# A change to a kernel

A Trainium2 kernel in raw Bass for eight cores. Each change is traced through the code before it is run; then its result is given, and at the end why.

## The inputs

From the reference program:

~~~python
D_MODEL = 1024
BATCH = 8
SEQ = 2048
DEPTH = 2
DEC_BATCH = 128
DEC_SEQ = 8
PAST_LEN = 16384
PAGE_SIZE = 128
N_MIXERS = 2
POOL_WINDOWS = (2, 4, 8, 16)
N_POOL_GROUPS = len(POOL_WINDOWS)
POOL_GROUP = D_MODEL // N_POOL_GROUPS
POOL_BUF = max(POOL_WINDOWS) - 1
CHUNK = 128
D_SGU = D_MODEL
N_SGU_GROUPS = 4
SGU_GROUP = D_SGU // N_SGU_GROUPS
D_FF = 4 * D_MODEL
EPS = 1e-6
N_POOL_LAYERS = (DEPTH + 1) // 2
N_SGU_LAYERS = DEPTH // 2
kernel_name = "pool_sgu_hybrid_decode_step"
def setup_inputs(seed: int = 0) -> dict:
    key = jax.random.key(seed)
    ks = jax.random.split(key, 24)
    f32 = jnp.float32
    nrm = lambda k, s, scale: jax.random.normal(k, s, f32) * scale
    return {
        "x_prompt": nrm(ks[0], (BATCH, SEQ, D_MODEL), 1.0),
        "x_sample": nrm(ks[1], (DEC_BATCH, DEC_SEQ, D_MODEL), 1.0),
        "c_prompt": nrm(ks[2], (BATCH, D_MODEL), 1.0),
        "c_sample": nrm(ks[3], (DEC_BATCH, D_MODEL), 1.0),
        "state_pool": nrm(ks[4], (N_POOL_LAYERS, DEC_BATCH, POOL_BUF, D_MODEL), 1.0),
        "norm_g": 1.0 + nrm(ks[5], (DEPTH, 2, D_MODEL), 0.05),
        "w_ada": nrm(ks[6], (DEPTH, D_MODEL, 6 * D_MODEL), 0.5 * D_MODEL ** -0.5),
        "b_ada": nrm(ks[7], (DEPTH, 6 * D_MODEL), 0.01),
        "w_pool": nrm(ks[8], (N_POOL_LAYERS, N_POOL_GROUPS, POOL_GROUP, POOL_GROUP), POOL_GROUP ** -0.5),
        "pool_scale": 1.0 + nrm(ks[9], (N_POOL_LAYERS, D_MODEL), 0.05),
        "sgu_w_in": nrm(ks[10], (N_SGU_LAYERS, D_MODEL, 2 * D_SGU), D_MODEL ** -0.5),
        "sgu_b_in": nrm(ks[11], (N_SGU_LAYERS, 2 * D_SGU), 0.01),
        "sgu_ln_g": 1.0 + nrm(ks[12], (N_SGU_LAYERS, D_SGU), 0.05),
        "sgu_ln_b": nrm(ks[13], (N_SGU_LAYERS, D_SGU), 0.01),
        "sgu_w_sp": nrm(ks[14], (N_SGU_LAYERS, N_SGU_GROUPS, CHUNK, CHUNK), CHUNK ** -0.5),
        "sgu_b_sp": 1.0 + nrm(ks[15], (N_SGU_LAYERS, N_SGU_GROUPS, CHUNK), 0.05),
        "sgu_w_out": nrm(ks[16], (N_SGU_LAYERS, D_SGU, D_MODEL), D_SGU ** -0.5),
        "mlp_w1": nrm(ks[17], (DEPTH, D_MODEL, D_FF), D_MODEL ** -0.5),
        "mlp_w2": nrm(ks[18], (DEPTH, D_FF, D_MODEL), D_FF ** -0.5),
        "final_g": 1.0 + nrm(ks[19], (D_MODEL,), 0.05),
    }
~~~

## The kernel

This version passes the check below. Parts that the changes do not touch are left out, as marked.

~~~python
import numpy as np
import concourse.bass as bass
import concourse.mybir as mybir
from concourse.bass_utils import run_bass_kernel_spmd
F32 = mybir.dt.float32
BF16 = mybir.dt.bfloat16
ALU = mybir.AluOpType
AF = mybir.ActivationFunctionType
D = 1024
NDC = 8
TP = 2048
TS = 128
T = TP + TS
NSEQ = 17
DFF = 4096
EPS = 1e-6
GR = [(0, 384), (384, 512), (896, 512), (1408, 384), (1792, 384)]
HW = T + 16 * len(GR)
SC = 2128
NRING = 6
NSQ = 9
GS = 5
RING = [(("ada", 0, 2), 0), (("ada", 0, 3), 1), (("wpool", 0, 0), 2), (("ada", 0, 4), 3), (("ada", 0, 5), 4),
# ... lines 24 to 34 left out
PIECES = [k for (k, s) in RING]
SLOT = dict(RING)
def pack_pieces(w_ada, w_pool, w_in, w_out, w1, w2):
    out = np.zeros((len(PIECES), 128, 4096), np.float32)
    src = {"ada": lambda l, a: w_ada[l][:, a * 512:(a + 1) * 512], "w1": lambda l, a: w1[l][:, a * 512:(a + 1) * 512],
           "w2": lambda l, a: w2[l][a * 512:(a + 1) * 512, :], "inu": lambda l, a: w_in[:, a * 512:(a + 1) * 512],
           "inv": lambda l, a: w_in[:, D + a * 512:D + (a + 1) * 512], "out": lambda l, a: w_out[:, a * 512:(a + 1) * 512],
           "wpool": lambda l, a: w_pool.reshape(1024, 256)}
    for i, (w, l, a) in enumerate(PIECES):
        blk = src[w](l, a)
        k = blk.shape[0] // 128
        m = blk.reshape(k, 128, blk.shape[1]).transpose(1, 0, 2).reshape(128, -1)
        out[i, :, 0:m.shape[1]] = m
    return out
class Signal:
    def __init__(self, nc, name, book, step=1):
        self.h = nc.alloc_semaphore(name)
        self.name = name
        self.book = book
        self.step = step
        self.n = 0
    def up(self, *key):
        self.n += self.step
        self.book[(self.name,) + key] = self.n
        return self.h
    def at(self, *key):
        if self.book["counted"]:
            return self.book[(self.name,) + key]
        return self.book.get((self.name,) + key, 1)
def last_reader(key):
    w, l, a = key
    if w == "ada":
        return ("ada", l, a)
    if w in ("w1", "w2"):
        g = GS if (l, a) == (0, 0) else 4
        return ("up", l, a, g, 3) if w == "w1" else ("dn", l, a, g, 7)
    if w == "inv":
        return ("gv", 4, 2, a)
    return ({"inu": "gu", "out": "ot"}[w], 4, a * 4 + 3)
def weave(na, nb):
    j = 0
    for i in range(na):
        yield 0, i
        while j < nb and (j + 1) * na <= (i + 1) * nb:
            yield 1, j
            j += 1
def steps(l):
    return [(b, g) for b in range(8) for g in ((4, 1, 2, 0, 3) if l == 1 and b == 7 else range(5))]
ASLOT = {}
# ... lines 84 to 88 left out
def build(book):
    nc = bass.Bass("TRN2", target_bir_lowering=False)
    def din(name, shape):
        return nc.dram_tensor(name, list(shape), F32, kind="ExternalInput")
    def dout(name, shape):
        return nc.dram_tensor(name, list(shape), F32, kind="ExternalOutput")
# ... lines 95 to 112 left out
    def sb(name, shape, dt):
        return nc.alloc_sbuf_tensor(name, list(shape), dt)
# ... lines 115 to 133 left out
    ps = [nc.alloc_psum_tensor("ps%d" % i, [128, 512], F32).ap() for i in range(8)]
    arb = arf.bitcast(BF16)
    sqf = sqt.bitcast(F32)
    def arF(lo, n):
        return arf[:, lo // 4:lo // 4 + n]
    def arB(lo, n):
        return arb[:, lo // 2:lo // 2 + n]
    def bcast(ap, *dims):
        return bass.AP(ap.tensor, ap.offset, [list(ap.ap[0])] + [list(d) for d in dims])
    V0, BIAS, WSPO, BINV, STMP = 16384, 24576, 28672, 30720, 32768
    bias = arF(BIAS, 1024).rearrange("p (c t) -> p c t", t=128)
    wsp = arB(WSPO, 1024).rearrange("p (g k t) -> p g k t", g=4, k=2)
    binv = arB(BINV, 1024)
    PSZ = 528 * 4 * 2
    WW, HH, H3, DS = V0, V0 + 4096, V0 + 9984, V0 + 14080
    GX = 6144
    VN, VPS, VBU, VFG, VBA, VLG, VLB, VCT, VRV, VCW = 0, 32, 40, 48, 56, 152, 160, 168, 304, 368
    def vcol(c, n=1):
        return vecs[:, c:c + n]
    def mod_bc(l, v, dc0, ndc):
        base = modT[:, l, v, dc0, 1:2]
        if ndc == 1:
            return bcast(base, [1, 16], [0, 8])
        return bcast(base, [NSEQ, ndc], [1, 16], [0, 8])
    def mcol(l, v, dc):
        return modT[:, l, v, dc, 0:1]
    def hb(g):
        return GR[g][0] + 16 * (g + 1)
    def pv(key, b):
        return ring[SLOT[key]].rearrange("p (a b) -> p a b", b=b)
    def pool_w(kind, k):
        return ring[3].rearrange("p (q a b) -> p q a b", q=2, b=256)[:, kind, k, :]
    def poolsum(g):
        o2 = V0 + (g % 2) * 2 * PSZ
        o4 = o2 + PSZ
        return arB(o2, 4 * 528).rearrange("p (c t) -> p c t", t=528), arB(o4, 4 * 528).rearrange("p (c t) -> p c t", t=528)
    def ubuf(g):
        n = GR[g][1]
        return arB(8192 * (g % 2), 8 * n).rearrange("p (f t) -> p f t", t=n)
    def hidden(l, b, g):
        n = GR[min(g, 4)][1]
        return arB(4096 * ASLOT[l, b, g], 4 * n).rearrange("p (f t) -> p f t", t=n)
    def up_cols(l, b, g):
        if (l, b) == (0, 0) and g >= 4:
            return (hb(4), 256, 0) if g == 4 else (SC, 128, 256)
        return hb(g), GR[g][1], 0
    def cols(tag):
        if tag == "ms":
            return TP, 128
        if tag == "f3":
            return GR[3][0], 256
        if tag == "fr":
            return GR[3][0] + 256, 128
        if tag == "m4":
            return GR[4][0], 256
        return GR[int(tag[1])]
    SUMMED = ("g0", "g1", "g2", "g3", "n0", "g4", "n1", "n2", "f4", "f1")
    INBANK = SUMMED + ("f2", "f0", "f3", "fr")
    SHARED = {"f2": (6, 7), "f0": (4, 5, 6, 7)}
    RBUF = {"p0": 0, "p1": 1, "m0": 0, "p2": 1, "m1": 0, "m2": 1, "p3": 0, "p4": 1, "m3": 0, "m4": 1, "ms": 0,
            "n3": 1, "n4": 0, "f2": 1, "f0": 0}
    ACCUM = {t: i % 4 for i, t in enumerate(SUMMED)}
    NORMBANK = 7
    def sig(name):
        return Signal(nc, name, book)
    def dma(name):
        return Signal(nc, name, book, 16)
# ... lines 201 to 206 left out
    tail_out, last_out, new_out, y_out = dma("tail_out"), dma("last_out"), dma("new_out"), dma("y_out")
    v_out = {"P": dma("vP_out"), "S": dma("vS_out")}
    acc = sig("acc")
    silu_d = sig("silu_done")
# ... lines 211 to 236 left out
    vn_d = sig("v_normed")
    mixb_d = sig("mix_biased")
    uv_d = sig("uv_done")
    vo_d = sig("v_scaled")
# ... lines 241 to 244 left out
    def tensor(pe):
        held = [None] * 8
        turn, nturn = [0], [7]
        def bank(b, freed, *key):
            if held[b] is not None:
                was, k = held[b]
                pe.wait_ge(was.h, was.at(*k))
            held[b] = (freed, key)
            return ps[b]
        def next_bank(name, freed, *key):
            b = turn[0]
            turn[0] = (b + 1) % nturn[0]
            book[("bank",) + name] = b
            return bank(b, freed, *key)
        def need_piece(key):
            s = ring_in[SLOT[key]]
            pe.wait_ge(s.h, s.at(key))
        def stat(tag):
            t0, n = cols(tag)
            last = z_d if tag in INBANK else ln_d
            if tag in ("f1", "f0"):
                book[("bank", "st", tag)] = 6
                p = bank(6, y_d, tag, 3 if tag == "f0" else 7)
            elif tag in ("f3", "fr"):
                p = next_bank(("st", tag), y_d, tag, 7)
            elif tag[0] == "f":
                p = bank(NORMBANK, y_d, tag, max(d for d in range(8) if d not in SHARED.get(tag, ())))
            elif tag in INBANK:
                p = bank(NORMBANK, smod_d, "root") if tag == "g4" else bank(NORMBANK, z_d, tag, 3)
            else:
                p = bank(NORMBANK, last, tag)
            if tag in SUMMED:
                pe.wait_ge(add_d.h, add_d.at(tag, 7))
                pe.matmul(p[:, 0:n], ones, sqt[:, 4096:4096 + n], start=True, stop=True).then_inc(acc.up("st", tag), 1)
                return
            if tag == "p0":
                pe.wait_ge(const_d.h, const_d.at("ones"))
            for dc in range(NDC):
                pe.wait_ge(sq_d.h, sq_d.at(tag, dc))
                si = book.get(("sq", tag, dc), 0)
                ins = pe.matmul(p[:, 0:n], ones, sqt[:, si * 512:si * 512 + n], start=(dc == 0), stop=(dc == 7))
            ins.then_inc(acc.up("st", tag), 1)
        def ada(l, a):
            key = ("ada", l, a)
            p = next_bank(key, mod_d, l, a, "sum")
            need_piece(key)
            if (l, a) == (0, 2):
                pe.wait_ge(silu_d.h, silu_d.at("c"))
            for jj in range(4):
                for dc in range(NDC):
                    ins = pe.matmul(p[:, jj * 32:jj * 32 + NSEQ], pv(key, 512)[:, dc, jj * 128:(jj + 1) * 128], siluT[:, dc, :],
                                    start=(dc == 0), stop=(dc == 7))
            ins.then_inc(acc.up(*key), 1)
        def busy(k):
            b = turn[0]
            turn[0] = (b + 1) % 7
            if held[b] is not None:
                was, kk = held[b]
                pe.wait_ge(was.h, was.at(*kk))
            held[b] = None
            for _ in range(k):
                pe.matmul(ps[b], ones, bcast(ones, [0, 4], [1, 128]), start=True, stop=True)
# ... lines 307 to 345 left out
        def up(l, b, g, fc):
            key = ("w1", l, b)
            c0, n, a0 = up_cols(l, b, g)
            p = next_bank(("up", l, b, g, fc), relu_d, l, b, g, fc)
            if fc == 0:
                need_piece(key)
                if b == 0 and g == GS:
                    pe.wait_ge(smod_d.h, smod_d.at(0, 1, 2))
                elif b == 0 and l == 1 and g == 4:
                    pe.wait_ge(smod_d.h, smod_d.at(1, 1, 2))
            for dc in range(NDC):
                if b == 0 and fc == 0 and g < GS:
                    if l == 0 and dc % 2:
                        pe.wait_ge(affv_d.h, affv_d.at("m%d" % g, dc))
                    else:
                        pe.wait_ge(affa_d.h, affa_d.at("mn"[l] + "%d" % g, dc))
                ins = pe.matmul(p[:, 0:n], pv(key, 512)[:, dc, fc * 128:(fc + 1) * 128], hT[:, dc, c0:c0 + n],
                                start=(dc == 0), stop=(dc == 7))
            ins.then_inc(acc.up("up", l, b, g, fc), 1)
# ... lines 365 to 397 left out
        def tab():
            p = next_bank(("tab",), tab_d, "bias", 7)
            for gi in range(4):
                pe.wait_ge(tab_d.h, tab_d.at("wsp", gi))
                ins = pe.matmul(p[:, gi * 128:(gi + 1) * 128], ones, wsp[:, gi, 0, :], start=True, stop=True)
            ins.then_inc(acc.up("tab"), 1)
# ... lines 404 to 417 left out
        def gv(g, tt, hf):
            key = ("inv", 1, hf)
            c0 = hb(g) + tt * 128
            p = next_bank(("gv", g, tt, hf), v_d, g, tt, hf)
            if g == 0 and tt == 0:
                need_piece(key)
                s = binv_in
                pe.wait_ge(s.h, s.at("b"))
                pe.wait_ge(const_d.h, const_d.at("first"))
            for dc in range(NDC):
                pe.matmul(p, hT[:, dc, c0:c0 + 128], pv(key, 512)[:, dc, :], start=(dc == 0), stop=False)
            pe.matmul(p, first, binv[:, hf * 512:(hf + 1) * 512], start=False, stop=True).then_inc(acc.up("gv", g, tt, hf), 1)
        def mx(g, cc):
            t0, n = GR[g]
            p = next_bank(("mx", g, cc), uv_d, g, cc)
            for tt in range(n // 128):
                if cc == 0:
                    pe.wait_ge(vn_d.h, vn_d.at(g, tt))
                kk = 1 if t0 + tt * 128 >= TP else 0
                c0 = hb(g) + tt * 128
                ins = pe.matmul(p[:, tt * 128:(tt + 1) * 128], hT[:, cc, c0:c0 + 128], wsp[:, cc // 2, kk, :], start=True, stop=True)
            ins.then_inc(acc.up("mx", g, cc), 1)
        def ot(g, dco):
            key = ("out", 1, dco // 4)
            n = GR[g][1]
            name = ("ot", g, dco)
            p = next_bank(name, st_d if g == 4 else x_d, *name)
            if dco % 4 == 0:
                need_piece(key)
            for cc in range(NDC):
                if dco == 0:
                    pe.wait_ge(uv_d.h, uv_d.at(g, cc))
                ins = pe.matmul(p[:, 0:n], pv(key, 512)[:, cc, (dco % 4) * 128:(dco % 4 + 1) * 128], ubuf(g)[:, cc, :],
                                start=(cc == 0), stop=(cc == 7))
            ins.then_inc(acc.up(*name), 1)
        def two(f, a, g, *js):
            for j in js:
                f(0, a, g, j)
# ... lines 456 to 535 left out
        up(0, 1, 1, 0)
        stat("ms")
        up(0, 1, 1, 1)
        for d in range(4):
# ... lines 540 to 543 left out
        dn(0, 1, 0, 4)
        dn(0, 1, 0, 5)
        up(0, 1, 1, 3)
        for d in range(0, 4, 2):
            dn(0, 0, GS, d)
            dn(0, 0, GS, d + 1)
            dn(0, 1, 0, 6 + d // 2)
        ada(1, 0)
        for d in range(4, 8):
            dn(0, 0, GS, d)
        for b, g in steps(0)[7:]:
            pb, pg = (b, g - 1) if g else (b - 1, 4)
            for kind, i in weave(4, 8):
                if kind == 0:
                    up(0, b, g, i)
                    if b == 7 and (g, i) in ((2, 3), (3, 3)):
                        stat("g%d" % (g - 2))
                else:
                    dn(0, pb, pg, i)
            if 1 <= b <= 6 and g in (1, 3) and (b, g) != (1, 1):
                ada(1, 2 * (b - 1) + (g == 3))
            if (b, g) == (6, 4):
                tab()
        for kind, i in weave(8, 8):
            if kind == 0:
                gu(0, i)
            else:
                dn(0, 7, 4, i)
        for tt in range(3):
            gv(0, tt, 0)
            gv(0, tt, 1)
            if tt == 1:
                stat("g2")
        for g in range(1, 5):
            nt = GR[g][1] // 128
            for kind, i in weave(7 + nt, 8):
                if kind == 1:
                    mx(g - 1, i)
                elif i < 8:
                    gu(g, i)
                    if g > 1 and i == 7:
                        stat("n%d" % (g - 2))
                else:
                    gv(g, i - 8, 0)
                    gv(g, i - 8, 1)
            gv(g, nt - 1, 0)
            gv(g, nt - 1, 1)
            for d in range(8):
                ot(g - 1, d)
                if g < 3 and d == 3:
                    stat("g%d" % (g + 2))
        for kind, i in weave(8, 4):
            if kind == 0:
                mx(4, i)
            else:
                up(1, 0, 0, i)
        stat("n3")
        for kind, i in weave(4, 8):
            if kind == 0:
                up(1, 0, 1, i)
            else:
                ot(4, i)
        for g in (2, 3):
            for kind, i in weave(4, 8):
                if kind == 0:
                    up(1, 0, g, i)
                    if (g, i) == (2, 2):
                        stat("n4")
                else:
                    dn(1, 0, g - 2, i)
        for kind, i in weave(4, 16):
            if kind == 0:
                up(1, 0, 4, i)
            else:
                dn(1, 0, 2 + i // 8, i % 8)
        prev = (0, 4)
        for b, g in steps(1)[5:-1]:
            if (b, g) == (7, 4):
                turn[0], nturn[0] = turn[0] % 6, 6
            for kind, i in weave(4, 8):
                if kind == 0:
                    up(1, b, g, i)
                    if b == 7 and (g, i) in ((2, 2), (0, 1)):
                        stat({2: "f4", 0: "f1"}[g])
                else:
                    dn(1, prev[0], prev[1], i)
            prev = (b, g)
        up(1, 7, 3, 0)
        for d in range(8):
            dn(1, 7, 0, d)
            if d == 2:
                stat("f2")
        for fc in range(1, 4):
            up(1, 7, 3, fc)
        stat("f0")
        for d in range(8):
            dn(1, 7, 3, d, 0)
        for d in range(6):
            dn(1, 7, 3, d, 1)
# ... lines 643 to 646 left out
    TILES = [(g, tt) for g in range(5) for tt in range(GR[g][1] // 128)]
    VTURN = TILES[:14] + ["smod"] + TILES[14:]
    def vslot(who):
        return V0 + 4096 * (VTURN.index(who) % 2)
    def scalar(act):
        slots = [None] * NSQ
        turn = [0]
        def claim(lo, hi, freed, *key):
            done = []
            for i in range(lo, hi):
                if slots[i] is not None and slots[i] not in done:
                    was, k = slots[i]
                    act.wait_ge(was.h, was.at(*k))
                    done.append(slots[i])
                slots[i] = (freed, key)
        def sq(tag, *dcs):
            t0, n = cols(tag)
            kind, g = tag[0], tag[1]
            for dc in dcs:
                if kind == "p":
                    if dc == 0:
                        s = x_in[int(g)]
                        act.wait_ge(s.h, s.at("x"))
                elif tag == "ms":
                    act.wait_ge(x_d.h, x_d.at("sp", dc // 4))
                elif kind == "m":
# ... lines 673 to 696 left out
        def root(tag):
# ... lines 698 to 703 left out
            if tag in RBUF:
                ri = RBUF[tag]
                if rheld[ri] is not None:
                    was, k = rheld[ri]
                    act.wait_ge(was.h, was.at(*k))
                rheld[ri] = {"ms": (smod_d, (0, 1, 0)), "n4": (smod_d, (1, 1, 0))}.get(tag, (z_d, (tag, 3)))
                if tag not in SHARED:
                    o = rstd[ri][:, 0:n]
# ... lines 712 to 715 left out
            act.activation(out=o, in_=o, func=AF.Exp, scale=-0.5).then_inc(root_d.up(tag), 1)
        def aff(tag, *dcs):
            g = int(tag[1])
            n = 256 if g == 4 else GR[g][1]
            l = int(tag[0] == "n")
            for dc in dcs:
                hs = hT[:, dc, hb(g):hb(g) + n]
                act.wait_ge(z_d.h, z_d.at(tag, dc // 2))
                if g == 0 and dc % 4 == 0:
                    act.wait_ge(mod_d.h, mod_d.at(l, 8 + dc // 4, "gain"))
                    act.wait_ge(mod_d.h, mod_d.at(l, 6 + dc // 4, "sum"))
                act.activation(out=hs, in_=hs, func=AF.Identity, bias=mcol(l, 3, dc), scale=mcol(l, 4, dc)).then_inc(affa_d.up(tag, dc), 1)
# ... lines 728 to 742 left out
        def hid(l, b, g, fc):
            _, n, a0 = up_cols(l, b, g)
            av = hidden(l, b, g)[:, fc, a0:a0 + n]
            act.wait_ge(relu_d.h, relu_d.at(l, b, g, fc))
            act.activation(out=av, in_=av, func=AF.Square).then_inc(hid_d.up(l, b, g, fc), 1)
        def both(l, b, g, *fcs):
            for fc in fcs:
                relu(l, b, g, fc)
                hid(l, b, g, fc)
        def gelu_u(g, fc):
            n = GR[g][1]
            act.wait_ge(acc.h, acc.at("gu", g, fc))
            if fc == 0:
                act.wait_ge(acc.h, acc.at(*(("dn", 0, 7, 2 + 2 * g, 7) if g < 2 else ("ot", g - 2, 7))))
            act.activation(out=ubuf(g)[:, fc, :], in_=ps[book.get(("bank", "gu", g, fc), 0)][:, 0:n], func=AF.Gelu, bias=vcol(VBU + fc),
                           scale=1.0).then_inc(u_d.up(g, fc), 1)
        def gelu_v(g, tt):
            i = VTURN.index((g, tt))
            for hf in range(2):
                act.wait_ge(acc.h, acc.at("gv", g, tt, hf))
                if hf == 0:
                    if i < 2:
                        act.wait_ge(tab_d.h, tab_d.at("wsp", 3))
                    elif VTURN[i - 2] == "smod":
                        act.wait_ge(smod_d.h, smod_d.at(1, 0, 2))
                    else:
                        act.wait_ge(vn_d.h, vn_d.at(*VTURN[i - 2]))
                act.activation(out=arF(vslot((g, tt)) + hf * 2048, 512), in_=ps[book.get(("bank", "gv", g, tt, hf), 0)],
                               func=AF.Gelu).then_inc(v_d.up(g, tt, hf), 1)
        def gain(tag, dc):
            t0, n = cols(tag)
            xs = xT[:, dc, t0:t0 + n]
            act.wait_ge(sq_d.h, sq_d.at(tag, dc))
            act.activation(out=xs, in_=xs, func=AF.Identity, scale=vcol(VFG + dc)).then_inc(gain_d.up(tag, dc), 1)
# ... lines 777 to 800 left out
        sq("m2", 0)
        aff("m0", 0, 2)
        aff("m1", 0, 2)
        sq("m2", 1, 2)
        aff("m0", 4, 6)
        aff("m1", 4, 6)
        sq("m2", 3, 4, 5, 6, 7)
        both(0, 0, 0, 0, 1)
# ... lines 809 to 813 left out
        for i in range(4):
            sq("p3", 2 + i)
            aff("m2", 2 * i)
        sq("p3", 6, 7)
        relu(0, 0, 0, 3)
# ... lines 819 to 840 left out
        sq("m4", 0)
        aff("m3", 0, 2, 4, 6)
        sq("m4", *range(1, 8))
        root("m4")
        both(0, 0, 2, 2)
        aff("m4", 0, 2, 4, 6)
        both(0, 0, 2, 3)
        both(0, 0, 3, *range(4))
        both(0, 0, 4, *range(4))
        both(0, 1, 0, 0, 1, 2)
        act.wait_ge(hist_d.h, hist_d.at("d", 3))
        sq("ms", *range(8))
        both(0, 1, 0, 3)
        relu(0, 1, 1, 0)
        root("ms")
        hid(0, 1, 1, 0)
        both(0, 1, 1, 1, 2)
# ... lines 858 to 875 left out
        for g in range(1, 5):
            for fc in range(8):
# ... lines 878 to 880 left out
                if g > 2:
                    aff("n%d" % (g - 3), fc)
                if g < 3 and fc > 1:
                    sq("g%d" % (g + 2), *((0, 1), (2, 3), (4,), (5,), (6,), (7,))[fc - 2])
# ... lines 885 to 888 left out
            if g == 4:
                aff("n2", *range(8))
            for dc in range(8 if g == 4 else 6):
                sq("n%d" % (g - 1), dc)
# ... lines 893 to 896 left out
        for fc in range(4):
            aff("n3", 2 * fc, 2 * fc + 1)
            both(1, 0, 1, fc)
            sq("n4", 2 * fc, 2 * fc + 1)
        both(1, 0, 2, 0, 1, 2)
        root("n4")
        both(1, 0, 2, 3)
        for fc in range(4):
            both(1, 0, 3, fc)
            aff("n4", 2 * fc, 2 * fc + 1)
        both(1, 0, 4, *range(4))
        for b, g in steps(1)[5:-1]:
# ... lines 909 to 939 left out
    def vector(dve):
        pend = [None]
        def z(tag, *ds):
            t0, n = cols(tag)
            if int(tag[1]) == 4:
                n = 256
            R = ps[NORMBANK] if tag in INBANK else rstd[RBUF[tag]]
            c0 = hb(int(tag[1]))
            for d in ds:
                if d == 0:
                    dve.wait_ge(root_d.h, root_d.at(tag))
                dve.tensor_tensor(out=hT[:, 2 * d:2 * d + 2, c0:c0 + n], in0=xT[:, 2 * d:2 * d + 2, t0:t0 + n],
                                  in1=bcast(R[:, 0:n], [0, 2], [1, n]), op=ALU.mult).then_inc(z_d.up(tag, d), 1)
        def halo(g):
            n = GR[g][1]
            a, b = hb(g) + n - 16, hb(g + 1) - 16
            dve.wait_ge(z_d.h, z_d.at("p%d" % g, 3))
            dve.tensor_copy(out=hT[:, :, b:b + 16], in_=hT[:, :, a:a + 16]).then_inc(z_d.up("halo", g), 1)
        def aff(tag, *dcs):
            g = int(tag[1])
            n = 256 if g == 4 else GR[g][1]
            l, vA, vS = (0, 4, 3) if tag[0] == "m" else (1, 1, 0)
            for dc in dcs:
                hs = hT[:, dc, hb(g):hb(g) + n]
                dve.wait_ge(z_d.h, z_d.at(tag, dc // 2))
                if g == 0 and dc % 4 < 2:
                    dve.wait_ge(mod_d.h, mod_d.at(l, 2 * vA + dc // 4, "gain"))
                    dve.wait_ge(mod_d.h, mod_d.at(l, 2 * vS + dc // 4, "sum"))
                dve.tensor_scalar(out=hs, in0=hs, scalar1=mcol(l, vA, dc), scalar2=mcol(l, vS, dc), op0=ALU.mult,
                                  op1=ALU.add).then_inc(affv_d.up(tag, dc), 1)
# ... lines 970 to 1003 left out
        def ada_all(l, a):
            ada(l, a, "sum")
            if a // 2 in (1, 4) or (l, a // 2) == (0, 2):
                ada(l, a, "gain")
        def xpm(g, *dcos):
            t0, n = GR[g][0], (GR[g][1] if g < 4 else 256)
            for dco in dcos:
                xs = xT[:, dco, t0:t0 + n]
                p = ps[book.get(("bank", "pm", g, dco), 0)]
                dve.wait_ge(acc.h, acc.at("pm", g, dco))
                if g == 0 and dco % 4 == 0:
                    dve.wait_ge(mod_d.h, mod_d.at(0, 4 + dco // 4, "gain"))
                dve.scalar_tensor_tensor(out=xs, in0=p[:, 0:n], scalar=mcol(0, 2, dco), in1=xs, op0=ALU.mult,
                                         op1=ALU.add).then_inc(x_d.up("pm", g, dco), 1)
        stmp = [0]
        added = [None, None]
        def flush():
            if pend[0] is not None:
                done, name, dco, so = pend[0]
                pend[0] = None
                xs = xT[:, dco, TP:T]
                dve.wait_ge(st_d.h, st_d.at(*done))
                dve.tensor_tensor(out=xs, in0=xs, in1=arF(so, 128), op=ALU.add).then_inc(x_d.up(*name), 1)
        def resid(kind, l, vG, dco, g, *rest, part=None):
            name = (kind,) + rest + (g, dco) + (() if part is None else (part,))
            p = ps[book.get(("bank",) + name, 0)]
            t0, n = GR[min(g, 4)]
            s0 = 0
            if g == GS:
                n = 0
            elif g == 4:
                n = 256
                s0 = 256
                if (kind, rest) == ("dn", (0, 0)):
                    s0 = None
            else:
                s0 = None
            if part is not None:
                t0, n = ((t0, 256), (t0 + 256, 128))[part]
            dve.wait_ge(acc.h, acc.at(*name))
            if (kind, rest, g) in (("dn", (0, 0), 0), ("ot", (), 0), ("dn", (1, 0), 0)) and dco % 4 == 0:
                dve.wait_ge(mod_d.h, mod_d.at(l, 2 * vG + dco // 4, "sum"))
            if n:
                xs = xT[:, dco, t0:t0 + n]
                dve.scalar_tensor_tensor(out=xs, in0=p[:, 0:n], scalar=mcol(l, vG, dco), in1=xs, op0=ALU.mult,
                                         op1=ALU.add).then_inc(x_d.up(*name), 1)
            if s0 is not None:
                i = stmp[0]
                stmp[0] = 1 - i
                so = STMP + 512 * i
                if added[i] is not None:
                    dve.wait_ge(x_d.h, x_d.at(*added[i]))
                added[i] = (kind + "s",) + name[1:]
                dve.tensor_tensor(out=arF(so, 128).rearrange("p (b t) -> p b t", t=8), in0=p[:, s0:s0 + 128].rearrange("p (b t) -> p b t", t=8),
                                  in1=mod_bc(l, vG, dco, 1), op=ALU.mult).then_inc(st_d.up(*name), 1)
            flush()
            if s0 is not None:
                pend[0] = (name, (kind + "s",) + name[1:], dco, so)
        def xdn(l, b, g, *dcos, part=None):
            for dco in dcos:
                resid("dn", l, 5, dco, g, l, b, part=part)
            if g >= 4 and dcos[-1] == 7:
                flush()
        def smod(l, k, i):
            tag, off = {(0, 1): ("ms", V0), (1, 0): ("g4", vslot("smod")), (1, 1): ("n4", vslot(TILES[15]))}[l, k]
            vA, vS = (1, 0) if k == 0 else (4, 3)
            tmp = arF(off, 1024).rearrange("p (c t) -> p c t", t=128)
            t4 = arF(off, 1024).rearrange("p (c b t) -> p c b t", c=8, t=8)
            if i == 0:
                R = R1s if tag == "g4" else (rstd[RBUF[tag]][:, 0:128] if tag == "ms" else rstd[RBUF[tag]][:, 256:384])
                dve.wait_ge(root_d.h, root_d.at(tag))
                if tag == "g4":
                    dve.wait_ge(smod_d.h, smod_d.at("root"))
                    dve.wait_ge(vn_d.h, vn_d.at(*TILES[12]))
                if tag == "n4":
                    dve.wait_ge(v_out["P"].h, v_out["P"].at("v"))
                dve.tensor_tensor(out=tmp, in0=xT[:, :, TP:T], in1=bcast(R, [0, 8], [1, 128]), op=ALU.mult).then_inc(smod_d.up(l, k, 0), 1)
            elif i == 1:
                dve.wait_ge(smod_d.h, smod_d.at(l, k, 0))
                dve.tensor_tensor(out=t4, in0=t4, in1=mod_bc(l, vA, 0, 8), op=ALU.mult).then_inc(smod_d.up(l, k, 1), 1)
            else:
                dve.wait_ge(smod_d.h, smod_d.at(l, k, 1))
                dve.tensor_tensor(out=hT[:, :, SC:SC + 128].rearrange("p c (b t) -> p c b t", t=8), in0=t4, in1=mod_bc(l, vS, 0, 8),
                                  op=ALU.add).then_inc(smod_d.up(l, k, 2), 1)
        dSf = arB(DS, 1024).rearrange("p (c t) -> p c t", t=8)
        Hf = arB(HH, 8 * 16 * 23).rearrange("p (c j) -> p c j", j=23)
        H4 = arB(HH, 8 * 16 * 23).rearrange("p (c b j) -> p c b j", c=8, j=23)
        h32 = arF(H3, 1024).rearrange("p (c t) -> p c t", t=128)
        h4 = arF(H3, 1024).rearrange("p (c b t) -> p c b t", c=8, t=8)
        S2 = sqt[:, 0:96 * 23].rearrange("p (c j) -> p c j", j=23)
        S4 = sqt[:, 2560:2560 + 64 * 23].rearrange("p (c j) -> p c j", j=23)
        def hist(i):
            if i == "x":
                dve.wait_ge(rootc_d.h, rootc_d.at("p4"))
                dve.wait_ge(acc.h, acc.at("pm", 3, 7))
                dve.tensor_tensor(out=h32, in0=xT[:, :, TP:T], in1=bcast(R1s, [0, 8], [1, 128]), op=ALU.mult).then_inc(hist_d.up("x"), 1)
            elif i == "a":
                dve.wait_ge(hist_d.h, hist_d.at("x"))
                dve.tensor_tensor(out=h4, in0=h4, in1=mod_bc(0, 1, 0, 8), op=ALU.mult).then_inc(hist_d.up("a"), 1)
            elif i == "s":
                dve.wait_ge(hist_d.h, hist_d.at("a"))
                dve.wait_ge(mod_d.h, mod_d.at(0, 1, "sum"))
                dve.tensor_tensor(out=h4, in0=h4, in1=mod_bc(0, 0, 0, 8), op=ALU.add).then_inc(hist_d.up("s"), 1)
            elif i == "c":
                dve.wait_ge(hist_in.h, hist_in.at("h"))
                dve.wait_ge(hist_d.h, hist_d.at("s"))
                dve.tensor_copy(out=H4[:, :, :, 15:23], in_=h4).then_inc(hist_d.up("c"), 1)
            elif i == 2:
                dve.wait_ge(hist_d.h, hist_d.at("c"))
                dve.wait_ge(acc.h, acc.at("st", "m4"))
                dve.tensor_tensor(out=S2[:, :, 1:23], in0=Hf[:, 32:128, 1:23], in1=Hf[:, 32:128, 0:22], op=ALU.add).then_inc(hist_d.up(2), 1)
                dve.tensor_tensor(out=dSf[:, 0:32, :], in0=Hf[:, 0:32, 15:23], in1=Hf[:, 0:32, 14:22], op=ALU.add).then_inc(hist_d.up("w2"), 1)
            elif i == 4:
                dve.wait_ge(hist_d.h, hist_d.at(2))
                dve.tensor_tensor(out=S4[:, :, 3:23], in0=S2[:, 32:96, 3:23], in1=S2[:, 32:96, 1:21], op=ALU.add).then_inc(hist_d.up(4), 1)
                dve.tensor_tensor(out=dSf[:, 32:64, :], in0=S2[:, 0:32, 15:23], in1=S2[:, 0:32, 13:21], op=ALU.add).then_inc(hist_d.up("w4"), 1)
            elif i == 8:
                dve.wait_ge(hist_d.h, hist_d.at(4))
                dve.tensor_tensor(out=dSf[:, 64:96, :], in0=S4[:, 0:32, 15:23], in1=S4[:, 0:32, 11:19], op=ALU.add).then_inc(hist_d.up("w8"), 1)
                dve.tensor_tensor(out=S2[:, 64:96, 7:23], in0=S4[:, 32:64, 7:23], in1=S4[:, 32:64, 3:19], op=ALU.add).then_inc(hist_d.up(8), 1)
            else:
                dve.wait_ge(hist_d.h, hist_d.at(8))
                dve.tensor_tensor(out=dSf[:, 96:128, :], in0=S2[:, 64:96, 15:23], in1=S2[:, 64:96, 7:15], op=ALU.add).then_inc(hist_d.up("w16"), 1)
        def histd(gi):
            dve.wait_ge(hist_d.h, hist_d.at("w%d" % (2 << gi)))
            dve.scalar_tensor_tensor(out=dSf[:, gi * 32:(gi + 1) * 32, :], in0=dSf[:, gi * 32:(gi + 1) * 32, :], scalar=1.0 / (2 << gi),
                                     in1=Hf[:, gi * 32:(gi + 1) * 32, 15:23], op0=ALU.mult, op1=ALU.subtract).then_inc(hist_d.up("d", gi), 1)
# ... lines 1131 to 1143 left out
        def vtile(g, tt):
            k = TILES.index((g, tt))
            L = lnst[k % 2]
            off = vslot((g, tt))
            for hf in range(2):
                dve.wait_ge(v_d.h, v_d.at(g, tt, hf))
                if hf == 0 and k >= 2:
                    dve.wait_ge(vn_d.h, vn_d.at(*TILES[k - 2]))
                dve.bn_stats(out=L[:, hf * 6:hf * 6 + 6], in_=arF(off + hf * 2048, 512)).then_inc(lnst_d.up(g, tt, hf), 1)
            dve.wait_ge(lnst_d.h, lnst_d.at(g, tt, 1))
            dve.bn_aggr(out=L[:, 12:14], in_=L[:, 0:12]).then_inc(lnst_d.up(g, tt, "a"), 1)
            dve.wait_ge(lnst_d.h, lnst_d.at(g, tt, "a"))
            dve.tensor_scalar(out=L[:, 14:15], in0=L[:, 13:14], scalar1=float(EPS), scalar2=None, op0=ALU.add).then_inc(lnst_d.up(g, tt, "e"), 1)
        def vnorm(g, tt):
            k = TILES.index((g, tt))
            L = lnst[k % 2]
            vf = arF(vslot((g, tt)), 1024)
            c0 = hb(g) + tt * 128
            dve.wait_ge(lnr_d.h, lnr_d.at(g, tt))
            dve.wait_ge(acc.h, acc.at("gv", g, tt, 1))
            dve.tensor_scalar(out=hT[:, :, c0:c0 + 128], in0=vf.rearrange("p (c t) -> p c t", t=128), scalar1=L[:, 12:13], scalar2=L[:, 15:16],
                              op0=ALU.subtract, op1=ALU.mult).then_inc(vn_d.up(g, tt), 1)
            if k >= 15:
                dve.wait_ge(vn_d.h, vn_d.at(g, tt))
                dve.tensor_scalar(out=vf, in0=vf, scalar1=L[:, 12:13], scalar2=L[:, 15:16], op0=ALU.subtract,
                                  op1=ALU.mult).then_inc(vo_d.up("f", k - 15), 1)
        def mixb(g, cc):
            npr = GR[g][1] if g < 4 else 256
            p = ps[book.get(("bank", "mx", g, cc), 0)]
            dve.wait_ge(acc.h, acc.at("mx", g, cc))
            if (g, cc) == (0, 0):
                dve.wait_ge(tab_d.h, tab_d.at("bias", 7))
            ins = dve.scalar_tensor_tensor(out=p[:, 0:npr].rearrange("p (a b) -> p a b", b=128), in0=p[:, 0:npr].rearrange("p (a b) -> p a b", b=128),
                                           scalar=vcol(VLG + cc), in1=bcast(bias[:, cc, :], [0, npr // 128], [1, 128]), op0=ALU.mult, op1=ALU.add)
            if g == 4:
                ins = dve.scalar_tensor_tensor(out=p[:, 256:384].rearrange("p (a b) -> p a b", b=8), in0=p[:, 256:384].rearrange("p (a b) -> p a b", b=8),
                                               scalar=vcol(VLG + cc), in1=bcast(bias[:, cc, :], [0, 16], [1, 8]), op0=ALU.mult, op1=ALU.add)
            ins.then_inc(mixb_d.up(g, cc), 1)
        def mixu(g, cc):
            n = GR[g][1]
            uv = ubuf(g)[:, cc, :]
            dve.wait_ge(u_d.h, u_d.at(g, cc))
            dve.wait_ge(mixb_d.h, mixb_d.at(g, cc))
            dve.tensor_tensor(out=uv, in0=ps[book.get(("bank", "mx", g, cc), 0)][:, 0:n], in1=uv, op=ALU.mult).then_inc(uv_d.up(g, cc), 1)
        def xot(g, *dcos):
            for dco in dcos:
                resid("ot", 1, 2, dco, g)
            if g == 4 and dcos[-1] == 7:
                flush()
        def y(tag, *dcs):
            t0, n = cols(tag)
            for dc in dcs:
                xs = xT[:, dc, t0:t0 + n]
                dve.wait_ge(root_d.h, root_d.at(tag))
                dve.scalar_tensor_tensor(out=xs, in0=xs, scalar=vcol(VFG + dc), in1=ps[book.get(("bank", "st", tag), NORMBANK)][:, 0:n], op0=ALU.mult,
                                         op1=ALU.mult).then_inc(y_d.up(tag, dc), 1)
        def vout(hf, k, what):
            vh = arF(vslot(TILES[15 + k]) + hf * 2048, 512)
            if what == "mul":
                dve.wait_ge(gain_in.h, gain_in.at(hf))
                dve.wait_ge(vo_d.h, vo_d.at("f", k))
                dve.tensor_tensor(out=vh, in0=vh, in1=arF(GX, 512), op=ALU.mult).then_inc(vo_d.up("mul", hf, k), 1)
            else:
                dve.wait_ge(shift_in.h, shift_in.at(hf))
                dve.wait_ge(vo_d.h, vo_d.at("mul", hf, k))
                dve.tensor_tensor(out=vh, in0=vh, in1=arF(BINV, 512), op=ALU.add).then_inc(vo_d.up("add", hf, k), 1)
# ... lines 1210 to 1275 left out
        psum(2, 8)
        aff("m0", 1, 3)
        xpm(2, 1)
        z("m1", 1)
# ... lines 1280 to 1282 left out
        z("m1", 3)
        aff("m1", 1, 3)
        ada_all(0, 7)
        aff("m0", 5, 7)
        aff("m1", 5, 7)
        xpm(2, 4, 5, 6, 7)
        z("m2", 0, 1, 2, 3)
        aff("m2", 1, 3, 5, 7)
        z("p3", 0, 1)
        ada_all(0, 10)
# ... lines 1293 to 1315 left out
        xpm(4, 1, 2)
        aff("m3", 1, 3, 5, 7)
        xpm(4, *range(3, 8))
        xdn(0, 0, 1, 0, 1, 2, 3)
        hist("x")
        z("m4", 0, 1, 2, 3)
        aff("m4", 1, 3, 5, 7)
        xdn(0, 0, 1, 4, 5, 6, 7)
        hist("a")
# ... lines 1325 to 1347 left out
        spx()
        smod(0, 1, 0)
        smod(0, 1, 1)
        smod(0, 1, 2)
        xdn(0, 1, 0, *range(6))
        for d in range(0, 4, 2):
# ... lines 1354 to 1357 left out
        for b, g in steps(0)[7:]:
            pb, pg = (b, g - 1) if g else (b - 1, 4)
            for d in range(8):
                xdn(0, pb, pg, d)
                if b == 7 and g == 3:
                    if d < 4:
                        z("g0", d)
                    else:
                        aff("g0", 2 * d - 8, 2 * d - 7)
                if b == 7 and g == 4 and d:
                    if d < 5:
                        z("g1", d - 1)
                    else:
                        aff("g1", *((0, 1), (2, 3, 4), (5, 6, 7))[d - 5])
            if 1 <= b <= 6 and g in (1, 3) and (b, g) != (1, 1):
                ada_all(1, 2 * (b - 1) + (g == 3))
            if (b, g) == (5, 4):
                w32 = arF(V0, 1024).rearrange("p (g k t) -> p g k t", g=4, k=2)
                m32 = arF(V0 + 4096, 256).rearrange("p (k t) -> p k t", k=2)
                dve.wait_ge(wsp_in.h, wsp_in.at("w"))
                dve.wait_ge(msk_in.h, msk_in.at("m"))
                dve.wait_ge(new_out.h, new_out.at("h"))
                for gi in range(4):
                    dve.tensor_tensor(out=wsp[:, gi, :, :], in0=w32[:, gi, :, :], in1=m32, op=ALU.mult).then_inc(tab_d.up("wsp", gi), 1)
            if (b, g) == (6, 4):
                p = ps[book.get(("bank", "tab"), 0)]
                dve.wait_ge(acc.h, acc.at("tab"))
                dve.wait_ge(bsp_in.h, bsp_in.at("b"))
                for cc in range(8):
                    dve.scalar_tensor_tensor(out=bias[:, cc, :], in0=p[:, (cc // 2) * 128:(cc // 2 + 1) * 128], scalar=vcol(VLB + cc), in1=bias[:, cc, :],
                                             op0=ALU.mult, op1=ALU.add).then_inc(tab_d.up("bias", cc), 1)
        xdn(0, 7, 4, *range(8))
        vtile(0, 0)
        vtile(0, 1)
        vnorm(0, 0)
        vtile(0, 2)
        vnorm(0, 1)
        vnorm(0, 2)
        z("g2", 0, 1, 2, 3)
        for g in range(1, 5):
            nt = GR[g][1] // 128
            for kind, i in weave(7 + nt, 8):
                if kind == 1:
                    mixb(g - 1, i)
                    if i:
                        mixu(g - 1, i - 1)
                    if g in (2, 3) and i < 4:
                        z("g%d" % (g + 1), i)
                        if (g, i) == (3, 3):
                            dve.tensor_copy(out=R1s, in_=ps[NORMBANK][:, 256:384]).then_inc(smod_d.up("root"), 1)
                elif i >= 8:
                    vtile(g, i - 8)
                    if i > 8:
                        vnorm(g, i - 9)
            mixu(g - 1, 7)
            vtile(g, nt - 1)
            vnorm(g, nt - 2)
            if g > 1:
                z("n%d" % (g - 2), 0, 1, 2, 3)
            vnorm(g, nt - 1)
            if g == 3:
                for i in range(3):
                    smod(1, 0, i)
            for d in range(8):
                xot(g - 1, d)
                if g < 4 and d < 4:
                    aff("g%d" % (g + 1), 2 * d, 2 * d + 1)
        for cc in range(8):
            mixb(4, cc)
            if cc:
                mixu(4, cc - 1)
        mixu(4, 7)
        z("n3", 0, 1, 2, 3)
        for d in range(8):
            xot(4, d)
            if d == 1:
                for k in range(2):
                    vout(0, k, "mul")
                for k in range(2):
                    vout(0, k, "add")
        xdn(1, 0, 0, 0, 1, 2, 3)
        for k in range(2):
            vout(1, k, "mul")
        for k in range(2):
            vout(1, k, "add")
        xdn(1, 0, 0, 4, 5, 6, 7)
        xdn(1, 0, 1, 0, 1, 2)
        z("n4", 0, 1, 2, 3)
        xdn(1, 0, 1, 3)
        smod(1, 1, 0)
        xdn(1, 0, 1, 4)
        smod(1, 1, 1)
        xdn(1, 0, 1, 5)
        smod(1, 1, 2)
        xdn(1, 0, 1, 6, 7)
        for g in (2, 3):
            xdn(1, 0, g, *range(8))
        prev = (0, 4)
        for b, g in steps(1)[5:-1]:
            for d in range(8):
                xdn(1, prev[0], prev[1], d)
                if b == 7 and g == 2:
                    if d == 3:
                        y("f4", 0, 1)
                    if d == 5:
                        y("f4", 2, 3, 4)
                    if d == 7:
                        y("f4", 5, 6, 7)
                if b == 7 and g == 0:
                    if d == 3:
                        y("f1", 0, 1)
                    if d in (4, 5, 6, 7):
                        y("f1", d - 2)
            prev = (b, g)
        y("f1", 6)
        xdn(1, 7, 0, 0, 1)
        y("f1", 7)
        xdn(1, 7, 0, 2, 3, 4)
        y("f2", 0)
        xdn(1, 7, 0, 5, 6, 7)
        y("f2", 1, 2, 3, 4, 5)
        xdn(1, 7, 3, 0, 1, 2, part=0)
        y("f0", 0)
        xdn(1, 7, 3, 3, 4, 5, 6, 7, part=0)
        xdn(1, 7, 3, *range(8), part=1)
        y("f0", 1, 2, 3)
        y("f3", *range(8))
        y("fr", *range(8))
    def gpsimd(pool):
        slot_of = {}
        def load_x(g):
            t0, n = GR[g]
            pool.dma_start(out=xT[:, :, t0:t0 + n], in_=d_xp.ap()[:, 8 * t0:8 * t0 + 8 * n].rearrange("p (c t) -> p c t", t=n)).then_inc(x_in[g].up("x"), 16)
        def load(*keys):
            for key in keys:
                s = SLOT[key]
                if s in slot_of:
                    was = slot_of[s]
                    if key == ("w2", 0, 1):
                        pool.wait_ge(acc.h, acc.at("pm", 4, 7))
                    elif was[0] == "wpool":
                        pool.wait_ge(poolw_d.h, poolw_d.at(7, 1))
                    else:
                        pool.wait_ge(acc.h, acc.at(*last_reader(was)))
# ... lines 1502 to 1508 left out
        def add(tag, *dcs):
# ... lines 1510 to 1512 left out
            for dc in dcs:
# ... lines 1514 to 1518 left out
                if dc == 7:
# ... lines 1520 to 1523 left out
                    if tag == "f4":
                        pool.wait_ge(acc.h, acc.at("st", "n4"))
                pool.tensor_tensor(out=o, in0=fa, in1=sqf[:, 512 * si:512 * si + n], op=ALU.add).then_inc(add_d.up(tag, dc), 1)
        def lnr(g, tt):
            L = lnst[TILES.index((g, tt)) % 2]
            pool.wait_ge(lnst_d.h, lnst_d.at(g, tt, "e"))
            pool.tensor_tensor(out=L[:, 15:16], in0=L[:, 14:15], in1=mhalf, op=ALU.pow).then_inc(lnr_d.up(g, tt), 1)
        def yp(tag, dc):
            t0, n = cols(tag)
            xs = xT[:, dc, t0:t0 + n]
            pool.wait_ge(gain_d.h, gain_d.at(tag, dc))
            pool.wait_ge(rootc_d.h, rootc_d.at(tag))
            pool.tensor_tensor(out=xs, in0=xs, in1=rstd[RBUF[tag]][:, 0:n], op=ALU.mult).then_inc(yp_d.up(tag, dc), 1)
# ... lines 1537 to 1576 left out
    def sync(sp):
# ... lines 1578 to 1585 left out
        sp.wait_ge(new_out.h, new_out.at("h"))
        sp.dma_start(out=arF(V0, 1024).rearrange("p (g k t) -> p g k t", g=4, k=2), in_=d_wsp.ap()).then_inc(wsp_in.up("w"), 16)
        sp.dma_start(out=arF(V0 + 4096, 256).rearrange("p (k t) -> p k t", k=2), in_=d_msk.ap()).then_inc(msk_in.up("m"), 16)
        sp.dma_start(out=arF(BIAS, 1024), in_=bass.AP(d_bsp, 0, [[0, 128], [1, 1024]])).then_inc(bsp_in.up("b"), 16)
        sp.wait_ge(acc.h, acc.at("ot", 2, 7))
        sp.wait_ge(acc.h, acc.at("gv", 4, 2, 1))
# ... lines 1592 to 1597 left out
        for k, (o, who) in enumerate(((o_vP, "P"), (o_vS, "S"))):
            sp.dma_start(out=o.ap(), in_=arF(vslot(TILES[15 + k]), 1024)).then_inc(v_out[who].up("v"), 16)
        for tag in ("f4", "f1", "f2", "f0", "f3", "fr"):
            t0, n = cols(tag)
# ... lines 1602 to 1610 left out
        sp.wait_ge(last_out.h, last_out.at("l"))
        sp.wait_ge(v_out["P"].h, v_out["P"].at("v"))
        sp.wait_ge(v_out["S"].h, v_out["S"].at("v"))
        sp.wait_ge(y_out.h, y_out.at("fr", 6))
    with nc.Block() as block:
# ... lines 1616 to 1621 left out
def build_program():
    book = {"counted": False}
    build(book)
    book["counted"] = True
    return build(book)
_CACHE = {}
def kernel(x_prompt, x_sample, c_prompt, c_sample, state_pool, norm_g, w_ada, b_ada, w_pool, pool_scale,
# ... lines 1629 to 1649 left out
    for gi in range(4):
        wsp_pack[:, gi, 0, :] = sgu_w_sp[0, gi].T
        wsp_pack[:, gi, 1, :] = np.tile(sgu_w_sp[0, gi][:8, :8].T, (16, 16))
        bsp_pack[0, gi * 256:(gi + 1) * 256] = np.tile(sgu_b_sp[0, gi], 2)
# ... lines 1654 to 1679 left out
    R = res.results
# ... lines 1681 to 1696 left out
~~~

## The check

Each version is built for the chip and then run in the instruction-level simulator with its race detector on. The run must end, and the outputs must be finite and agree with the reference within bounds. A version can fail by a data race, a semaphore race, a deadlock, NaN or inf, wrong values, a read of memory that it has not written, or a refusal by the build. The simulator fills memory that was never written with NaN and refuses most reads of bytes that still belong to an earlier tile.

## Change 1, to the kernel above

~~~diff
--- before.py
+++ after.py
@@ -590,7 +590,7 @@
             gv(g, nt - 1, 1)
             for d in range(8):
                 ot(g - 1, d)
-                if g < 3 and d == 3:
+                if g < 3 and d == 5:
                     stat("g%d" % (g + 2))
         for kind, i in weave(8, 4):
             if kind == 0:
@@ -1065,7 +1065,7 @@
             if g >= 4 and dcos[-1] == 7:
                 flush()
         def smod(l, k, i):
-            tag, off = {(0, 1): ("ms", V0), (1, 0): ("g4", vslot("smod")), (1, 1): ("n4", vslot(TILES[15]))}[l, k]
+            tag, off = {(0, 1): ("ms", V0), (1, 0): ("g4", vslot("smod")), (1, 1): ("n4", BIAS)}[l, k]
             vA, vS = (1, 0) if k == 0 else (4, 3)
             tmp = arF(off, 1024).rearrange("p (c t) -> p c t", t=128)
             t4 = arF(off, 1024).rearrange("p (c b t) -> p c b t", c=8, t=8)
@@ -1076,7 +1076,7 @@
                     dve.wait_ge(smod_d.h, smod_d.at("root"))
                     dve.wait_ge(vn_d.h, vn_d.at(*TILES[12]))
                 if tag == "n4":
-                    dve.wait_ge(v_out["P"].h, v_out["P"].at("v"))
+                    dve.wait_ge(mixb_d.h, mixb_d.at(4, 7))
                 dve.tensor_tensor(out=tmp, in0=xT[:, :, TP:T], in1=bcast(R, [0, 8], [1, 128]), op=ALU.mult).then_inc(smod_d.up(l, k, 0), 1)
             elif i == 1:
                 dve.wait_ge(smod_d.h, smod_d.at(l, k, 0))
@@ -1412,16 +1412,16 @@
             mixu(g - 1, 7)
             vtile(g, nt - 1)
             vnorm(g, nt - 2)
-            if g > 1:
-                z("n%d" % (g - 2), 0, 1, 2, 3)
             vnorm(g, nt - 1)
             if g == 3:
                 for i in range(3):
                     smod(1, 0, i)
             for d in range(8):
                 xot(g - 1, d)
-                if g < 4 and d < 4:
-                    aff("g%d" % (g + 1), 2 * d, 2 * d + 1)
+                if g > 1 and d < 4:
+                    z("n%d" % (g - 2), d)
+                if g < 4 and 2 < d < 7:
+                    aff("g%d" % (g + 1), 2 * d - 6, 2 * d - 5)
         for cc in range(8):
             mixb(4, cc)
             if cc:
@@ -1435,21 +1435,19 @@
                     vout(0, k, "mul")
                 for k in range(2):
                     vout(0, k, "add")
-        xdn(1, 0, 0, 0, 1, 2, 3)
+        xdn(1, 0, 0, 0, 1, 2, 3, 4, 5)
+        z("n4", 0, 1, 2, 3)
+        smod(1, 1, 0)
+        xdn(1, 0, 0, 6)
+        smod(1, 1, 1)
+        xdn(1, 0, 0, 7)
+        smod(1, 1, 2)
+        xdn(1, 0, 1, 0, 1, 2, 3)
         for k in range(2):
             vout(1, k, "mul")
         for k in range(2):
             vout(1, k, "add")
-        xdn(1, 0, 0, 4, 5, 6, 7)
-        xdn(1, 0, 1, 0, 1, 2)
-        z("n4", 0, 1, 2, 3)
-        xdn(1, 0, 1, 3)
-        smod(1, 1, 0)
-        xdn(1, 0, 1, 4)
-        smod(1, 1, 1)
-        xdn(1, 0, 1, 5)
-        smod(1, 1, 2)
-        xdn(1, 0, 1, 6, 7)
+        xdn(1, 0, 1, 4, 5, 6, 7)
         for g in (2, 3):
             xdn(1, 0, g, *range(8))
         prev = (0, 4)
~~~

### Trace

1. Hunks in order.
 (a) PE: `stat("g3")`, `stat("g4")` move from after `ot(g-1,3)` to after `ot(g-1,5)`; bank 7 and the seven-bank rotation.
 (b) `smod(1,1,*)`: scratch moves from `vslot(TILES[15])` to `BIAS`; SBUF region `arf`.
 (c) Its guard changes from `v_out["P"]` to `mixb_d(4,7)`.
 (d) DVE: in g=2,3,4 `z("n%d")` moves from before the last `vnorm` into the `xot` loop; in g=1,2,3 `aff("g%d")` shifts from d=0..3 to d=3..6. Semaphores `z_d`, `affv_d`.
 (e) DVE: `z("n4")` and `smod(1,1,*)` come earlier; `vout(1,..)` comes later, from after `xdn(1,0,0,3)` to after `xdn(1,0,1,3)`.

2. Indices of (d). d=3..6 gives `2*d-6` = 0,2,4,6 and `2*d-5` = 1,3,5,7, so all eight chunks of g2, g3 and g4 are still produced once. `z` runs with d=0..3, again complete; `root_d` is waited at d==0, and DVE issues the rest behind it.

3. Bank 7 sequence under (a) and (d). PE takes it for g2, g3, n0, g4, n1, n2, n3. For g4, `bank(NORMBANK, z_d, "g4", 3)` waits on the previous holder, n0: `z_d(n0,3)`, now issued after `xot(1,3)`. Could this close a cycle? `xot(1,3)` needs `acc(ot,1,3)`, and PE has issued ot(1,0..5) before the stat. No cycle there. n1 waits on `smod_d("root")`, whose copy still sits in the g=3 weave. n2 waits on z(n1,3), after `xot(2,3)`, whose matmul precedes gu(4,7). n3 waits on z(n2,3), after `xot(3,3)`, and PE has all of ot(3,*) ahead of `stat("n3")`.

4. Does the later stat need a bank that ACT frees too late? In g=1 the PE tail is mx(0,7), gv(1,3,0), gv(1,3,1), ot(0,0)... With seven banks, ot(0,4) reuses the bank of mx(0,7) and ot(0,5) that of gv(1,3,0), which needs `v_d(1,3,0)`. So stat g3 now lies behind gelu_v(1,3). A deadlock needs ACT to place root g3 before gelu_v(1,3). The lines placing that root are left out. The printed `sq("n0",0..5)` at the end of the iteration needs xot(0,0..5), which already follows `vtile(1,3)` and so gelu_v(1,3). No printed line contradicts the new order.

5. Does delaying z n(g-2) behind `vnorm(g,nt-1)` stall it? That vnorm needs `lnr` on the pool, which needs the "e" statistic. `vtile(g,nt-1)` already preceded the old z, so gelu_v for the last tile lies before any ACT instruction that needs z, such as `aff("n2")`. The pool could only be caught if it waited on something from z before that lnr; add(n(g-1)) depends on the sq after xot, and xot follows the last vnorm in both orders. The pool order itself is left out.

6. Data of the moved z and aff. z(n0) writes hT at hb(0), whose last readers mx(0,*) ran in g=1; z(n1) and z(n2) are likewise one group behind. xot(g-1) writes xT of group g-1, z reads group g-2: disjoint. `gu(g+1)` follows ot(g-1,7) on PE, while aff(g+1) needs only ot(g-1,0..6). In g=3, smod(1,0) now precedes z(n1), but it reads R1s, not bank 7, so no conflict follows.

7. Bytes of (b). BIAS is 24576, 1024 fp32 is 4096 bytes, ending at 28672 = WSPO. It covers `bias` exactly. The last bias read is mixb(4,7). For g==4 that is two DVE instructions, with the increment on the second; DVE is FIFO, so the second's completion covers the first, and `mixu` relies on the same increment for both halves. The guard `mixb_d(4,7)` therefore covers every reader. HH/H3/DS overlap BIAS only in layer 0, before `bsp_in`.

8. Does the MLP hidden buffer reach BIAS? `hidden` is `4096*ASLOT`; slot 6 would be exactly 24576. The ASLOT lines are left out. V0 = 16384 lies just above four 4096-byte slots, and ubuf fills the same 16384 bytes, which suggests slots 0..3. Nothing printed puts a hidden buffer at 24576.

9. The lost wait on `v_out["P"]`: it protected V0 against the DMA reading it. The scratch is no longer there, and no later printed writer of V0 exists; sync still waits on both v_out at the end. That removal is harmless.

10. z(n4) earlier. DVE stops after xdn(1,0,0,5) for root n4. PE order for g=2: up0 dn0 dn1 up1 dn2 dn3 up2 stat dn4 dn5 up3 dn6 dn7. Root n4 on ACT follows `both(1,0,2,0,1,2)`, whose up matmuls are all before the stat. The stat needs sq(n4), which needs xot(4,*), complete before. No DVE work after z(n4) is needed, provided relu(1,0,2,0..2) does not wait for `vout(1)`.

11. That proviso matters, since vout(1) now follows z(n4). Which bytes does vout(1) hold? GX 6144..8192, BINV 30720..32768 and the two vslots. While up(1,0,0) and up(1,0,1) run, ubuf(4) holds 0..6144, so their natural slots are 2 and 3; (1,0,2) then falls on slot 0, bytes 0..4096, away from GX. With that rotation no vo_d wait is needed before root n4. ASLOT and part of relu are unseen, so this is not proven.

12. The next hidden buffer, (1,0,3), would then be slot 1: 4096 + 3072 = 7168, overlapping GX. Is relu(1,0,3,2) ordered behind vout(1,1,"mul")? Formerly up(1,0,3,2) reused the bank of dn(1,0,0,7), whose x_d followed vout(1), an implicit order. Now vout(1) follows xdn(1,0,1,3), so that chain no longer covers it. An explicit vo_d wait in relu would close it; those lines are left out. If such a wait exists, is there a cycle? xdn(1,0,1,3) needs dn(1,0,1,3), reusing the bank of dn(1,0,0,6), already freed by DVE. No cycle.

13. The rest of smod n4. It writes hT at SC after mx(4,*), since every mixb(4,*) has consumed `acc`. It reads rstd[0][:,256:384] after root n4. `up(1,0,4,0)` still waits on `smod_d(1,1,2)`. The xT sample columns are final after the flush of xot(4,7). The moved scratch is SBUF fp32 as before, so legality is unchanged.

14. Weighing. No printed line yields a certain failure. The riskiest new access, the scratch on `bias`, is closed by `dve.wait_ge(mixb_d.h, mixb_d.at(4, 7))`. The remaining doubt is the later read of GX against the layer-1 hidden buffer, which depends on omitted relu lines and would appear as a data race. The forecast is a pass, with moderate confidence.

Verdict before the run: it passes the check (chance of passing: 64 in 100).

### Result

The version passed the check.

## Why change 1 passed

A near version deadlocked:

~~~text
DeadlockException: Deadlock detected!
simulate(): machine quiescent with 5 timeline(s) still parked — deadlock:
  Core 0: DVE waits for PE, PE waits for DVE.
  Core 0: DVE is stuck at I-13791 (EventSemaphore, just before kernel.py:1048): acc (Sem126) is 649 and must be >= 651. PE I-5566 (Matmult, kernel.py:278) would add 1, but comes 2 instructions after I-5564, where PE is stuck; 578 more instructions would add to it.
  Core 0: PE is stuck at I-5564 (EventSemaphore, just before kernel.py:278): z_done (Sem142) is 60 and must be >= 64. DVE I-13794 (TensorTensor, kernel.py:951) would add 1, but comes 3 instructions after I-13791, where DVE is stuck; 23 more instructions would add to it.
[cut]
~~~

From that version to this one:

~~~diff
--- before.py
+++ after.py
@@ -591,5 +591,5 @@
             for d in range(8):
                 ot(g - 1, d)
-                if g < 3 and d == 3:
+                if g < 3 and d == 5:
                     stat("g%d" % (g + 2))
         for kind, i in weave(8, 4):
@@ -1419,8 +1419,8 @@
             for d in range(8):
                 xot(g - 1, d)
-                if g < 4 and d < 4:
-                    aff("g%d" % (g + 1), 2 * d, 2 * d + 1)
-                if g > 1 and d > 3:
-                    z("n%d" % (g - 2), d - 4)
+                if g > 1 and d < 4:
+                    z("n%d" % (g - 2), d)
+                if g < 4 and 2 < d < 7:
+                    aff("g%d" % (g + 1), 2 * d - 6, 2 * d - 5)
         for cc in range(8):
             mixb(4, cc)
~~~

The place most easily broken is bank 7 between n0 and g4. In the g=2 pass, `stat("g4")` takes the bank through `bank(NORMBANK, smod_d, "root")`, which first waits for the release that `stat("n0")` recorded with `bank(NORMBANK, z_d, tag, 3)`: the last z, `z("n0", 3)`. PE is in order, so any `ot` queued behind that stat cannot feed DVE until the z has run.

The near version put `z("n%d" % (g - 2), d - 4)` at `d > 3`, with the stat after `ot(1,3)`. DVE then waited for ot(1,4) before its first z of n0. The numbers fit: acc 649 is likely ot(1,3), 650 the stat and 651 ot(1,4); z_done 60 must reach 64, the four z of n0. I-13794, the first z, comes three instructions after I-13791, and the stat's single matmul I-5566 two after I-5564. The message does not name the tags, so the pairing is likely.

Now `if g > 1 and d < 4:` with `z("n%d" % (g - 2), d)` puts the last z after `xot(1,3)`, and `d == 5` puts the stat after ot(1,5). By the code, the z move decides: with the old z, stat after ot(1,5) would still block ot(1,6) and ot(1,7), which z(n0,2) and z(n0,3) follow (not run). The z move with the old stat place would close no such cycle by the code (not run).

On a chip. No chip run of this version is shown, and a pass in the simulator leaves that open.

The trace in hindsight. The forecast was right. Step 3 decided it: `z_d(n0,3)` comes after `xot(1,3)`, while PE has already issued ot(1,0..5). Step 14 names the scratch on `bias` as the riskiest access, whereas the near run failed at the bank of step 3.

Two false steps. Step 3 gives the call for g4 as `bank(NORMBANK, z_d, "g4", 3)`; for that tag the code calls `bank(NORMBANK, smod_d, "root")`, and the wait on `z_d(n0,3)` is the release that n0 recorded, so the step's conclusion stands. Step 7 says "HH/H3/DS overlap BIAS". DS is 16384 + 14080 = 30464, above BIAS's end at 28672; HH (20480 to 26368) and H3 (26368 to 30464) do overlap.

Steps 8, 11 and 12 rested on unprinted ASLOT lines, step 12 also on relu, part of step 4 on omitted ACT lines. Step 13's "SBUF fp32" rests on unprinted declarations. In the simulator the pass settles the GX race doubt and the root-order doubts; it does not show which line closes GX.

To carry over. When releases of a PSUM bank move into a loop that consumes matmuls, check that the last release needs only matmuls queued on PE before the instruction that waits for that bank.
